# A change to a kernel

A Trainium2 kernel in Tile for eight cores. Each change is traced through the code before it is run; then its result is given, and at the end why.

## The inputs

From the reference program:

~~~python
D_MODEL = 2048
BATCH = 1
SEQ = 256
DEPTH = 1
A_HEADS = 8
A_HEAD_DIM = 128
A_WIDTH = A_HEADS * A_HEAD_DIM
MOBA_BLOCK = 256
MOBA_TOPK = 3
MOBA_Q_CHUNK = 16
ROPE_THETA = 500000.0
ROPE_DIM = A_HEAD_DIM // 4
R_HEADS = 8
R_KEY_DIM = 128
R_VAL_DIM = 128
R_KWIDTH = R_HEADS * R_KEY_DIM
R_VWIDTH = R_HEADS * R_VAL_DIM
R_CHUNK = 64
N_BRANCH = 2
D_FF = 4 * D_MODEL
D_IN = 3 * A_WIDTH + 2 * R_KWIDTH + 2 * R_VWIDTH + N_BRANCH * D_MODEL
EPS = 1e-6
kernel_name = "hybrid_moba_hgrn2_gated_merge_block"
_drawn_inputs = setup_float32
def setup_float32(seed: int = 0) -> dict:
    key = jax.random.key(0)
    ks = jax.random.split(key, 16)
    f32 = jnp.float32
    def nrm(k, shape, fan_in):
        return jax.random.normal(k, shape, f32) * (fan_in ** -0.5)
    def gain(k, shape):
        return 1.0 + 0.02 * jax.random.normal(k, shape, f32)
    return {
        "x": jax.random.normal(ks[0], (BATCH, SEQ, D_MODEL), f32),
        "w_in": nrm(ks[1], (DEPTH, D_MODEL, D_IN), D_MODEL),
        "b_gate": 0.02 * jax.random.normal(ks[2], (DEPTH, N_BRANCH, D_MODEL), f32),
        "attn_norm_g": gain(ks[3], (DEPTH, D_MODEL)),
        "q_norm_g": gain(ks[4], (DEPTH, A_HEAD_DIM)),
        "k_norm_g": gain(ks[5], (DEPTH, A_HEAD_DIM)),
        "hgrn_lb_logits": 0.5 * jax.random.normal(ks[6], (DEPTH + 1, R_KWIDTH), f32),
        "hgrn_out_norm_g": gain(ks[7], (DEPTH, R_VAL_DIM)),
        "w_up_a": nrm(ks[8], (DEPTH, A_WIDTH, D_MODEL), A_WIDTH),
        "w_up_r": nrm(ks[9], (DEPTH, R_VWIDTH, D_MODEL), R_VWIDTH),
        "w_out": nrm(ks[10], (DEPTH, D_MODEL, D_MODEL), D_MODEL),
        "mlp_norm_g": gain(ks[11], (DEPTH, D_MODEL)),
        "w_mlp1": nrm(ks[12], (DEPTH, D_MODEL, D_FF), D_MODEL),
        "w_mlp2": nrm(ks[13], (DEPTH, D_FF, D_MODEL), D_FF),
    }
def setup_float32(seed=0):
    import zlib
    import numpy as np
    out = dict(_drawn_inputs(seed))
    spreads = {}
    factors = {'b_gate': 8.0,
     'attn_norm_g': 7.369,
     'q_norm_g': 8.0,
     'k_norm_g': 8.0,
     'hgrn_lb_logits': 2.976,
     'hgrn_out_norm_g': 31.956,
     'mlp_norm_g': 9.127}
    for name, (base, spread) in spreads.items():
        noise = np.random.default_rng([zlib.crc32(name.encode()), seed]).standard_normal(out[name].shape)
        drawn = base * np.exp(spread * noise) if base else spread * noise
        out[name] = jnp.asarray(drawn.astype(out[name].dtype))
    for name, factor in factors.items():
        out[name] = (out[name] * factor).astype(out[name].dtype)
    return out
def setup_inputs():
    return {k: jnp.asarray(v).astype(jnp.bfloat16) for k, v in setup_float32(0).items()}
~~~

## The kernel

This version passes the check below. Parts that the changes do not touch are left out, as marked.

~~~python
import numpy as np
import concourse.bass as bass
from concourse import mybir
from concourse.libnrt import PhysicalAddress, logical_to_physical_core_id
from concourse.replica_groups import get_dma_mask_from_physical
BF = mybir.dt.bfloat16
F32 = mybir.dt.float32
I8 = mybir.dt.int8
ACT = mybir.ActivationFunctionType
ALU = mybir.AluOpType
AX = mybir.AxisListType
EPS = 1e-6
CORES = ("core_a", "core_b", "hbm")
def input_shard_spec():
    return {
        "w_up_a": (None, None, CORES),
        "w_up_r": (None, None, CORES),
        "w_out": (None, None, CORES),
        "w_mlp1": (None, None, CORES),
        "b_gate": (None, None, CORES),
        "mlp_norm_g": (None, CORES),
        "hgrn_lb_logits": (None, CORES),
    }
P2, P3, P4, P5 = 31.8, 39.0, 45.4, 51.0
P6 = P5 + 16.8
LEVELS = ((23.1, 23.4, 23.75, 24.05, 24.75, 25.05), (23.85, 24.1, 24.5, 24.75, 25.2, 25.52),
          (24.6, 24.95, 25.2, 25.45, 26.3, 28.7421), (25.3, 25.6, 25.62, 25.64, 27.3, 28.7422),
          (25.7, 25.8, 25.82, 25.84, 28.76, 28.9), (26.32, 26.4, 26.42, 26.44, 29.02, 29.06),
          (28.733, 28.745, 28.75, 28.755, 29.07, 29.14), (28.95, 0, 28.97, 0, 29.2, 0))
ON_POOL = (0, 1, 2, 3, 5, 6)
LOADS_C = (19.3, 20.0)
LOADS_GAINS = 21.0
LOADS_G = (22.4, 23.6, 24.45, 24.46)
LOADS_GATE = ((25.9, 27.6), (28.7306, 28.9))
LOADS_UP = (29.18, 29.5)
LOADS_OUT = (36.2, 37.8)
LOADS_W1 = ((40.06, 0, 0, 4), (41.6, 0, 1, 4), (41.7, 0, 2, 4), (44.77, 0, 6, 2), (45.41, 0, 7, 2), (48.39, 1, 0, 4), (50.98, 1, 1, 4), (50.981, 1, 2, 4),
            (50.982, 1, 3, 4), (51.9, 2, 0, 8), (52.1, 2, 1, 8), (52.13, 3, 0, 8), (52.14, 3, 1, 8))
LOADS_W2L = ((53.1, 0, 0), (53.11, 0, 1), (54.1, 1, 0), (54.11, 1, 1), (55.0, 2, 0), (55.1, 2, 1))
FOLD = {(0, 0): 8, (0, 1): 8, (1, 0): 4, (1, 1): 5}
LOADS_W2G = ((69.4, 0, 0), (69.45, 1, 0), (76.2, 0, 1), (78.1, 1, 1))
def _tables():
    pos = np.arange(256, dtype=np.float32)
    inv = (500000.0 ** (-np.arange(0, 32, 2, dtype=np.float32) / 32)).astype(np.float32)
    ang = pos[:, None] * inv[None, :]
    cos = np.cos(ang).astype(np.float32).reshape(2, 128, 16)
    sin = np.sin(ang).astype(np.float32).reshape(2, 128, 16)
    rope = np.concatenate([cos, cos, -sin, sin], axis=2).transpose(1, 0, 2)
    s = np.arange(128)[:, None]
    masks = np.zeros((128, 8, 64), np.int8)
    for l in range(7):
        c = 1 << l
        masks[:, l] = s // c == np.repeat(np.arange(0, 128 // c, 2), c)[None, :]
    return np.ascontiguousarray(rope), masks
def _after(tc, later, first):
    tc.add_manual_dep(
        later.ins, first.ins.name,
        mybir.DependencyInfo(mybir.DependencyClass.Sync, mybir.DependencyReason.DATA),
        reason="a load issued behind an exchange",
    )
def kernel(tc, ins, outs):
    nc = tc.nc
    out = outs[0]
    V, S, G, T = nc.vector, nc.scalar, nc.gpsimd, nc.tensor
    rope_np, masks_np = _tables()
    rope_d = nc.inline_tensor(rope_np)
    masks_d = nc.inline_tensor(masks_np)
    steps = []
    def at(place):
        def add(fn):
            steps.append((place, len(steps), fn))
            return fn
        return add
    last = {}
    def mm(*args, **kw):
        last["pe"] = T.matmul(*args, **kw)
    def paced(place, *loads):
        def run():
            for load in loads:
                _after(tc, load(), last["pe"])
        steps.append((place, len(steps), run))
    def mms(place, calls, each, size=4):
        for i in range(0, len(calls), size):
            def run(part=calls[i:i + size]):
                for args, kw in part:
                    mm(*args(), **kw)
            steps.append((place + i * each, len(steps), run))
    ET = mybir.EngineType
    with tc.manual_schedule(engines={ET.PE, ET.DVE, ET.Activation, ET.Pool, ET.SP}), \
         tc.sbuf_pool(name="cst", bufs=1) as cst, \
         tc.sbuf_pool(name="wts", bufs=1) as wts, \
         tc.sbuf_pool(name="act", bufs=1) as act, \
         tc.sbuf_pool(name="rot", bufs=2) as rot, \
         tc.psum_pool(name="pmm", bufs=4) as pmm, \
         tc.psum_pool(name="psm", bufs=4) as psm:
        def sb(name, shape, dt=BF, pool=None, **kw):
            return (pool or act).tile(shape, dt, name=name, **kw)
        def mm_bank(name, shape):
            return pmm.tile(shape, F32, name=name, tag="mm")
        def sm_bank(name, shape, dt=F32):
            return psm.tile(shape, dt, name=name, tag="sm")
        e1 = [sb(f"e1_{b}", [128, 256]) for b in range(2)]
        r1 = [sb(f"r1_{b}", [128, 8, 256]) for b in range(2)]
        e2 = [sb(f"e2_0", [128, 2, 128]), [sb(f"e2_1{j}", [128, 128]) for j in range(2)]]
        r2 = [[sb(f"r2_0", [128, 8, 2, 128])], [sb(f"r2_1{j}", [128, 8, 128]) for j in range(2)]]
        e3 = [[sb(f"e3_{h}{j}", [128, 128]) for j in range(2)] for h in range(2)]
        r3 = [[sb(f"r3_{h}{j}", [128, 8, 128]) for j in range(2)] for h in range(2)]
        eq = sb("eq", [128, 2], F32)
        rq = sb("rq", [128, 8, 2], F32)
        eu = sb("eu", [128, 2, 256])
        ru = sb("ru", [128, 8, 2, 256])
        r4 = [[sb(f"r4_{h}{c}", [128, 8, 128]) for c in range(2)] for h in range(2)]
        r5 = [[sb(f"r5_{h}{c}", [128, 8, 128]) for c in range(2)] for h in range(2)]
        x1r = sb("x1r", [128, 2, 2, 128])
        rA = sb("rA", [128, 2, 256], F32)
        rB = sb("rB", [128, 2, 258], F32)
        rC = sb("rC", [128, 2, 2, 128])
        shared = [rA, rB, rC] + r1 + r2[0] + r2[1] + r3[0] + r3[1] + [rq, ru, x1r] + r4[0] + r4[1] + r5[0] + r5[1]
        with tc.collective(replica_groups=[list(range(8))], shared_outs=[t[:] for t in shared], sems=len(shared)) as cc:
            sem_of = {id(t): cc.sems[i] for i, t in enumerate(shared)}
            pids = {}
            at(9.2)(lambda: pids.__setitem__("v", nc.vector.partition_id()))
            def pair_swap(dst, src, copy_at, wait_at):
                @at(copy_at)
                def _():
                    own = bass.ds(pids["v"] % 2, 1)
                    V.tensor_copy(dst[:, own], src[:, own])
                at(wait_at)(lambda: cc.wait_inc(sem_of[id(dst)], 16, acquire=[dst[:]]))
            def swap(dst, src):
                for arm in tc.SwitchCoreId([mybir.EngineType.Pool], n=128):
                    me = arm.logical % 2
                    to = PhysicalAddress.from_phys(logical_to_physical_core_id(arm.logical + 1 - 2 * me, arm.node_id_4), node_id=arm.node_id_4)
                    mask = get_dma_mask_from_physical(arm.pa.phys, to.phys)
                    assert mask.bit_count() == 16
                    cc.remote_dma(dst[:, me], src[:, 1 - me], remote_sem=sem_of[id(dst)],
                                  pid=to.pnc, routing_id=to.rid, dma_engine_mask=mask)
            def to_ranks(dst, sends, got):
                for arm in tc.SwitchCoreId([ET.Pool], n=128):
                    rank = arm.logical % 8
                    at_phys = [logical_to_physical_core_id(arm.logical - rank + r, arm.node_id_4) for r in range(8)]
                    for r, d, src in sends(rank):
                        to = PhysicalAddress.from_phys(at_phys[r], node_id=arm.node_id_4)
                        cc.remote_dma(d, src, remote_sem=sem_of[id(dst)], pid=to.pnc, routing_id=to.rid,
                                      dma_engine_mask=get_dma_mask_from_physical(arm.pa.phys, to.phys))
                    n = sum(get_dma_mask_from_physical(at_phys[r], arm.pa.phys).bit_count() for r in got(rank))
                    if n:
                        cc.wait_inc(sem_of[id(dst)], n, acquire=[dst[:]])
            def gather(dst, src, pat="R p a t -> S p R a t"):
                n = cc.remote_dma_broadcast_einops(dst[:], src if isinstance(src, bass.AP) else src[:], remote_sem=sem_of[id(dst)], repeat=pat)
                cc.wait_inc(sem_of[id(dst)], n, acquire=[dst[:]])
            def part(e, h, j):
                return e[h][j][:] if isinstance(e[h], list) else e[h][:, j, :]
            def landed(r, h, k):
                return r[h][k % 2][:, k // 2, :] if len(r[h]) == 2 else r[h][0][:, k // 2, k % 2, :]
            def k_order(r, h):
                return list(range(16)) if len(r[h]) == 1 else list(range(0, 16, 2)) + list(range(1, 16, 2))
            def spread(e, r, h, j):
                if len(r[h]) == 2:
                    gather(r[h][j], e[h][j], "R p t -> S p R t")
                elif j == 1:
                    gather(r[h][0], e[h])
# ... lines 162 to 167 left out
            for c in range(2):
                for h in range(2):
                    nc.sync.dma_start(out=x[h][:, c * 1024:(c + 1) * 1024], in_=ins["x"][0, h * 128:(h + 1) * 128, c * 1024:(c + 1) * 1024])
            pid = nc.sync.partition_id()
            ident = sb("ident", [128, 128], pool=cst)
            G.memset(ident[:], 1.0)
            G.affine_select(out=ident[:], in_=ident[:], compare_op=ALU.is_equal, fill=0.0, base=0, pattern=[[-1, 128]], channel_multiplier=1)
            nc.gpsimd.dma_start(out=vec[16:20, :], in_=ins["b_gate"][0].rearrange("b (k p) -> (b k) p", p=128))
            nc.gpsimd.dma_start(out=vec[20:22, :], in_=ins["hgrn_lb_logits"][:, :])
            nc.gpsimd.dma_start(out=vec[22:23, :], in_=ins["hgrn_out_norm_g"][:, :])
            nc.gpsimd.dma_start(out=vec2[:], in_=ins["mlp_norm_g"][0, :].rearrange("(k p) -> k p", p=128))
            rope = sb("rope", [128, 2, 64], F32, pool=cst)
            identf = sb("identf", [128, 128], F32, pool=cst)
            G.tensor_copy(identf[:], ident[:])
            mhalf = sb("mhalf", [128, 4], F32, pool=cst)
            G.memset(mhalf[:], -0.5)
            ones_b = sb("ones_b", [128, 128], pool=cst)
            G.memset(ones_b[:], 1.0)
            AT = sb("AT", [128, 2, 128])
            G.memset(AT[:], 0.0)
            causal = sb("causal", [128, 128], pool=cst)
            G.memset(causal[:], 0.0)
            G.affine_select(out=causal[:], in_=causal[:], compare_op=ALU.is_ge, fill=-1e30, base=0, pattern=[[-1, 128]], channel_multiplier=1)
            masks = sb("masks", [128, 8, 64], I8, pool=cst)
            diag = sb("diag", [128, 1, 128], I8, pool=cst)
            G.tensor_copy(diag[:, 0, :], ident[:])
            def rsqrt(dst, src, mult, n):
                G.tensor_scalar(dst, src, mult, EPS, ALU.mult, ALU.add)
                G.tensor_tensor(dst, dst, mhalf[:, 0:n], ALU.pow)
            win = ins["w_in"]
            par = pid % 2
            def load_in(dst, col, width, a=0, n=16):
                return nc.sync.dma_start(out=dst[:, a:a + n, :], in_=win[0, a * 128:(a + n) * 128, bass.ds(pid * width + col, width)].rearrange("(k p) c -> p k c", p=128))
            def load_pair(dst, even_col, odd_col, a, n=8):
                c = pid * 128 + even_col + par * (odd_col - 128 - even_col)
                return nc.sync.dma_start(out=dst[:, a * n:(a + 1) * n, :], in_=win[0, a * n * 128:(a + 1) * n * 128, bass.ds(c, 256)].rearrange("(k p) c -> p k c", p=128))
            def load_k(dst, src, a, n=8):
                return nc.sync.dma_start(out=dst[:, a * n:a * n + n, :], in_=src[a * n * 128:(a + 1) * n * 128, :].rearrange("(k p) c -> p k c", p=128))
            wA = sb("wA", [128, 16, 256], pool=wts, tag="w8_0")
            wB = sb("wB", [128, 16, 256], pool=wts, tag="w8_1")
            wC = sb("wC", [128, 16, 256], pool=wts, tag="wig")
            wG = sb("wG", [128, 16, 128], pool=wts)
            wg = [sb(f"wg{b}", [128, 16, 256], pool=wts, tag=f"w8_{2 + b}") for b in range(2)]
            for a in range(4):
                load_pair(wA, 4096, 3072, a, 4)
            for a in range(2):
                load_pair(wB, 0, 1024, a)
            gains = sb("gains", [128, 2, 128], pool=cst)
            def load_gain(j, name):
                return nc.sync.dma_start(out=gains[:, j, :], in_=ins[name][0:1, :].to_broadcast([128, 128]))
            nc.sync.dma_start(out=rope[:], in_=rope_d[:, :, :])
            nc.sync.dma_start(out=masks[:], in_=masks_d[:, :, :])
            load_gain(0, "q_norm_g")
            xo = sb("xo", [128, 2, 256])
            xq = sb("xq", [128, 2, 2, 128])
            wupt = sb("wupt", [128, 2, 8, 256], pool=wts, tag="wup")
            wo = sb("wo", [128, 16, 256], pool=wts)
            w1 = [sb(f"w1_{i}", [128, 16, 256], pool=wts) for i in range(2)]
            up_names = ("w_up_a", "w_up_r")
            def load_up(b):
                return nc.sync.dma_start(out=wupt[:, b], in_=ins[up_names[b]][0].rearrange("(k p) c -> p k c", p=128))
            def load_w1(i, a, n):
                return load_k(w1[i], ins["w_mlp1"][0, :, i * 256:(i + 1) * 256], a, n)
            for a in range(2):
                paced(LOADS_C[a], lambda a=a: load_pair(wC, 5120, 2048, a))
            for q in range(4):
                paced(LOADS_G[q], lambda q=q: load_in(wG, 6144, 128, q * 4, 4))
            for b in range(2):
                for a in range(2):
                    paced(LOADS_GATE[b][a], lambda b=b, a=a: load_in(wg[1 - b], (9216, 7168)[b], 256, a * 8, 8))
            for b in range(2):
                paced(LOADS_UP[b], lambda b=b: load_up(b))
                paced(LOADS_OUT[b], lambda b=b: load_k(wo, ins["w_out"][0], b))
            @at(P2 + 2.9)
            def _():
                pid_s = nc.scalar.partition_id()
                for h in range(2):
                    S.copy(xo[:, h, :], x[h][:, bass.ds(pid_s * 256, 256)])
            @at(P2 + 3)
            def _():
                pid_s = nc.scalar.partition_id()
                for c in range(2):
                    for h in range(2):
                        S.copy(xq[:, c, h], x[h][:, bass.ds(pid_s * 128 + c * 1024, 128)])
            def _():
                pwm = mm_bank("pwm", [128, 256])
                for i in range(14):
                    T.matmul(pwm[:], warm[:, 0:128], warm[:], start=True, stop=True)
            at(9.1)(_)
            banks = {}
            col = sb("col", [128, 32], F32, pool=cst)
            @at(12.3)
            def _():
                pv = sm_bank("pv", [128, 16], BF)
                T.transpose(pv[:], vec[0:16, :], ident[0:16, 0:16])
                V.tensor_copy(col[:, 0:16], pv[:])
            hT = sb("hT", [128, 16, 256])
            ss = sb("ss", [128, 2, 2], F32)
            rs = sb("rs", [128, 2], F32)
            rsh = sb("rsh", [128, 2], F32)
            rs2 = sb("rs2", [128, 2], F32)
            junk = [sb(f"junk{i}", [128, 1032 if i == 1 else 1024], tag=f"j{i}")[:, 0:1024] for i in range(4)]
            hT_place = {(0, 0): 12.7, (0, 1): 13.4, (1, 0): 14.2, (1, 1): 15.0}
            def turn(c, h):
                m = 5 if c == 0 else 6
                k0 = c * 8
                pt = sm_bank("pt", [128, m, 128], BF)
                pu = pmm.tile([128, 8 - m, 128], BF, name="pt2", tag="mm")
                for k in range(8):
                    T.transpose(pt[:, k, :] if k < m else pu[:, k - m, :], x[h][:, (k0 + k) * 128:(k0 + k + 1) * 128], ident[:])
                V.tensor_tensor(hT[:, k0:k0 + m, h * 128:(h + 1) * 128], pt[:],
                                col[:, k0:k0 + m].unsqueeze(2).to_broadcast([128, m, 128]), ALU.mult)
                for k in range(m, 8):
                    S.activation(hT[:, k0 + k, h * 128:(h + 1) * 128], pu[:, k - m, :], ACT.Copy, scale=col[:, k0 + k:k0 + k + 1])
            for (c, h), p in hT_place.items():
                at(p)(lambda c=c, h=h: turn(c, h))
            @at(11.6)
            def _():
                for h in range(2):
                    S.activation(junk[h], x[h][:, 0:1024], ACT.Square, accum_out=ss[:, h, 0:1])
            dg = sb("dg", [128, 2, 2, 128], tag="tgt10")
            @at(16.5)
            def _():
                S.activation(junk[2], x[0][:, 1024:2048], ACT.Square, accum_out=ss[:, 0, 1:2])
                V.scalar_tensor_tensor(junk[3], x[1][:, 1024:2048], 1.0, x[1][:, 1024:2048], ALU.mult, ALU.mult, accum_out=ss[:, 1, 1:2])
                G.tensor_tensor(rs[:], ss[:, :, 0], ss[:, :, 1], ALU.add)
                rsqrt(rs[:], rs[:], 1.0 / 2048, 2)
            @at(19.0)
            def _():
                for h in range(2):
                    V.tensor_scalar(dg[:, 0, h, :], identf[:], rs[:, h:h + 1], None, ALU.mult)
                for h in range(2):
                    V.scalar_tensor_tensor(dg[:, 1, h, :], identf[:], rs[:, h:h + 1], dg[:, 0, h, :], ALU.mult, ALU.subtract)
                G.tensor_scalar(rsh[:], rs[:], 0.5, 0.0, ALU.mult, ALU.add)
                G.tensor_tensor(rs2[:], rs[:], rs[:], ALU.mult)
                G.tensor_scalar(rs2[:], rs2[:], 1.0 / 128, 0.0, ALU.mult, ALU.add)
            RB = sb("RB", [128, 256], F32)
            @at(20.57)
            def _():
                prb = sm_bank("prb", [128, 2, 128])
                for i in range(2):
                    T.matmul(prb[:], ones_b[:], dg[:, i], start=(i == 0), stop=(i == 1))
                S.copy(RB[:], prb[:].rearrange("p h t -> p (h t)"))
            hb = sb("hb", [128, 4], F32, pool=cst)
            lb = sb("lb", [128, 4], F32, pool=cst)
            paced(LOADS_GAINS, lambda: load_gain(1, "k_norm_g"))
            @at(19.45)
            def _():
                pv2 = sm_bank("pv2", [128, 23], BF)
                T.transpose(pv2[:], vec[:], ident[0:23, 0:23])
                banks["pv2"] = pv2
            @at(19.9)
            def _():
                V.tensor_copy(col[:, 16:23], banks["pv2"][:, 16:23])
                V.tensor_tensor(lb[:, 3:4], col[:, 20:21], col[:, 21:22], ALU.subtract)
                S.activation(lb[:, 3:4], lb[:, 3:4], ACT.Tanh, scale=0.5)
                V.tensor_scalar(hb[:], col[:, 16:20], 0.5, None, ALU.mult)
                V.tensor_scalar(lb[:, 0:1], lb[:, 3:4], 0.25, 0.75, ALU.mult, ALU.add)
                V.tensor_scalar(lb[:, 1:2], lb[:, 3:4], -0.25, 0.25, ALU.mult, ALU.add)
                V.tensor_scalar(lb[:, 2:3], lb[:, 3:4], 0.25, -0.25, ALU.mult, ALU.add)
            mg = sb("mg", [128, 2], F32, pool=cst)
            mgh = sb("mgh", [128, 2], F32, pool=cst)
            @at(33.5)
            def _():
                pv3 = sm_bank("pv3", [128, 2], BF)
                T.transpose(pv3[:], vec2[:], ident[0:2, 0:2])
                V.tensor_copy(mg[:], pv3[:])
                V.tensor_scalar(mgh[:], mg[:], 0.5, None, ALU.mult)
            def proj_calls(w, c0, ps, t0=0, n=256, ks=range(16)):
                return [((lambda k=k: (ps(), w[:, k, c0:c0 + 128], hT[:, k, t0:t0 + n])), dict(start=(k == 0), stop=(k == 15))) for k in ks]
            def tok_calls(w, ps, h):
                return [((lambda k=k: (ps(), hT[:, k, h * 128:(h + 1) * 128], w[:, k, :])), dict(start=(k == 0), stop=(k == 15))) for k in range(16)]
            def open_bank(place, key, shape):
                at(place)(lambda: banks.__setitem__(key, mm_bank(key, shape)))
            def bank(key):
                return lambda: banks[key][:]
            sA = sb("sA", [128, 2, 256], F32, tag="j0")
            sB = sb("sB", [128, 2, 258], F32, tag="j1")
            sC = sb("sC", [128, 2, 2, 128], tag="j2")
            for a in range(2):
                open_bank(15.4, f"pA{a}", [128, 256])
                mms(15.5 + a * 1.05, proj_calls(wA, a * 128, bank(f"pA{a}"), ks=range(8)), 0.131)
                mms(17.6 + a * 1.05, proj_calls(wA, a * 128, bank(f"pA{a}"), ks=range(8, 16)), 0.131)
                @at(18.4 + a * 1.05)
                def _(a=a):
                    S.copy(sA[:, a, :], banks[f"pA{a}"][:])
            @at(19.6)
            def _():
                swap(rA, sA)
            pair_swap(rA, sA, 20.5, 21.39)
            for h in range(2):
                open_bank(19.45 + h * 2.65, f"pB{h}", [128, 2, 128])
                mms(19.5 + h * 2.65, tok_calls(wB, bank(f"pB{h}"), h), 0.135)
                def evac(h=h):
                    pB = banks[f"pB{h}"]
                    dst = sB[:, :, h * 128:(h + 1) * 128]
                    S.copy(dst, pB[:])
                    for a in range(2):
                        jk = sb("jk", [128, 128], pool=rot)
                        if h == 0 or a == 0:
                            S.activation(jk[:], pB[:, a, :], ACT.Square, accum_out=sB[:, a, 256 + h:257 + h])
                        else:
                            V.scalar_tensor_tensor(jk[:], pB[:, a, :], 1.0, sB[:, a, h * 128:(h + 1) * 128], ALU.mult, ALU.mult, accum_out=sB[:, a, 256 + h:257 + h])
                at((22.7, 24.45)[h])(evac)
            @at(24.46)
            def _():
                swap(rB, sB)
            pair_swap(rB, sB, 24.97, 25.53)
            for h in range(2):
                open_bank(24.35 + h * 2.65, f"pC{h}", [128, 2, 128])
                mms(24.4 + h * 2.65, tok_calls(wC, bank(f"pC{h}"), h), 0.14)
                @at((26.7, 28.7325)[h])
                def _(h=h):
                    S.activation(sC[:, :, h, :], banks[f"pC{h}"][:], ACT.Copy, scale=rs[:, h:h + 1])
            @at(28.734)
            def _():
                swap(rC, sC)
            pair_swap(rC, sC, 29.061, 29.44)
            tg = sb("tg", [128, 2, 128], F32)
            gg = sb("gg", [128, 2, 128], F32)
            for h in range(2):
                open_bank((28.7304, 28.79)[h], f"pG{h}", [128, 128])
                for i, call in enumerate(tok_calls(wG, bank(f"pG{h}"), h)):
                    mms(((28.7305, 28.7308, 28.732, 28.77), (28.8, 28.81, 29.03, 29.08))[h][i // 4], [call], 0)
                @at((29.15, 29.21)[h])
                def _(h=h):
                    S.activation(tg[:, h, :], banks[f"pG{h}"][:], ACT.Tanh, scale=rsh[:, h:h + 1])
                @at(30.3 + h * 0.01)
                def _(h=h):
                    V.tensor_scalar(gg[:, h, :], tg[:, h, :], 1.0, None, ALU.add)
            f = sb("f", [128, 256], F32)
            KS = sb("KS", [128, 256], F32)
            Q = sb("Q", [128, 256], F32)
            QP = sb("QP", [128, 256], F32)
            tq = sb("tq", [128, 256], F32, tag="tgt11")
            tf = sb("tf", [128, 256], F32, tag="tgt00")
            QKd = sb("QKd", [128, 2, 256])
            tots = sb("tots", [128, 256], F32, tag="tgt01")
            AT7 = sb("AT7", [128, 128])
            @at(21.4)
            def _():
                V.tensor_tensor(rA[:, 0, :], rA[:, 0, :], RB[:], ALU.mult)
                S.activation(tf[:], rA[:, 0, :], ACT.Tanh, scale=0.5)
                V.tensor_tensor(rA[:, 1, :], rA[:, 1, :], RB[:], ALU.mult)
                S.activation(tq[:], rA[:, 1, :], ACT.Tanh, scale=0.5)
                G.tensor_scalar(KS[:], tf[:], lb[:, 2:3], lb[:, 1:2], ALU.mult, ALU.add)
                V.tensor_scalar(f[:], tf[:], lb[:, 1:2], lb[:, 0:1], ALU.mult, ALU.add)
                V.scalar_tensor_tensor(Q[:], tq[:], 1.0, rA[:, 1, :], ALU.add, ALU.mult)
                V.tensor_tensor(QP[:], Q[:], f[:], ALU.mult)
                G.tensor_copy(QKd[:, 0, :], Q[:])
            @at(22.9)
            def _():
                G.tensor_scalar(QKd[:, 1, :], tf[:], lb[:, 2:3], lb[:, 1:2], ALU.mult, ALU.add)
            @at(25.0)
            def _():
                pd = sm_bank("pd", [128, 2, 128])
                for h in range(2):
                    T.matmul(pd[:, h, :], QKd[:, 1, h * 128:(h + 1) * 128], QKd[:, 0, h * 128:(h + 1) * 128], start=True, stop=True)
                banks["pd"] = pd
            at(28.742)(lambda: V.copy_predicated(AT[:], diag[:].to_broadcast([128, 2, 128]), banks["pd"][:]))
            def tot(l):
                if l == 0:
                    return f[:].rearrange("p (b w) -> p b w", w=2)
                n = 256 >> l
                o = 256 - 2 * n
                return tots[:, o:o + n].rearrange("p (b w) -> p b w", w=2)
            def v4(t, c):
                return t[:].rearrange("p (b w c) -> p b w c", w=2, c=c)
            def level(l, cK, gK, cQ, gQ, prod, merge):
                c = 1 << l
                nb = 128 // c
                X = {}
                @at(cK)
                def _():
                    X[0] = sb("X", [128, 256], pool=rot, tag="X", bufs=6)
                    S.copy(v4(X[0], c)[:, :, 0, :], v4(KS, c)[:, :, 0, :])
                at(cQ)(lambda: S.copy(v4(X[0], c)[:, :, 1, :], v4(QP, c)[:, :, 1, :]))
                @at(prod)
                def _():
                    if l == 7:
                        p = sm_bank("pa7", [128, 128])
                        T.matmul(p[:], X[0][:, 0:128], X[0][:, 128:256], start=True, stop=True)
                        S.copy(AT7[:], p[:])
                        return
                    p = sm_bank("pa", [128, 2, 64])
                    for h in range(2):
                        T.matmul(p[:, h, :], X[0][:, h * 128:(h + 1) * 128],
                                 X[0][:, h * 128:(h + 1) * 128].rearrange("p (b w c) -> p b w c", w=2, c=c)[:, :, 1, :], start=True, stop=True)
                    X[1] = p
                if l == 7:
                    return
                @at(gK)
                def _():
                    t = tot(l)
                    V.tensor_tensor(v4(KS, c)[:, :, 0, :], v4(KS, c)[:, :, 0, :], t[:, :, 1:2].to_broadcast([128, nb, c]), ALU.mult)
                    if l < 6:
                        V.tensor_tensor(tot(l + 1).rearrange("p b w -> p (b w)"), t[:, :, 0], t[:, :, 1], ALU.mult)
                @at(gQ)
                def _():
                    E = G if l in ON_POOL else V
                    E.tensor_tensor(v4(QP, c)[:, :, 1, :], v4(QP, c)[:, :, 1, :], tot(l)[:, :, 0:1].to_broadcast([128, nb, c]), ALU.mult)
                def hi(ap):
                    return ap.rearrange("p h (b w c) -> p h b w c", w=2, c=c)[:, :, :, 1, :]
                at(merge)(lambda: V.copy_predicated(
                    hi(AT[:]), masks[:, l:l + 1, :].to_broadcast([128, 2, 64]).rearrange("p h (b c) -> p h b c", c=c),
                    X[1][:].rearrange("p h (b c) -> p h b c", c=c)))
            for l, place in enumerate(LEVELS):
                level(l, *place)
            scale = 128 ** -0.5
            qg = sb("qg", [128, 2, 2, 128], F32)
            rqk = sb("rqk", [128, 2, 2], F32)
# ... lines 479 to 484 left out
            def _():
                V.tensor_tensor(qg[:], rB[:, :, 0:256].rearrange("p j (h d) -> p j h d", h=2), gains[:, 0:2, :].unsqueeze(2).to_broadcast([128, 2, 2, 128]), ALU.mult)
            def tab(lo, n):
                return rope[:, :, lo:lo + n].unsqueeze(1).to_broadcast([128, 2, 2, n])
            for j_ in (1, 0):
                @at(25.54 if j_ else 26.45)
                def _(j=j_):
                    E = V if j else G
                    E.tensor_tensor(rqk[:, j, :], rB[:, j, 256:258], rs2[:], ALU.mult)
                    E.tensor_scalar(rqk[:, j, :], rqk[:, j, :], 1.0, EPS, ALU.mult, ALU.add)
                @at(25.645 if j_ else 26.451)
                def _(j=j_):
                    G.tensor_tensor(rqk[:, j, :], rqk[:, j, :], mhalf[:, 0:2], ALU.pow)
                    if j == 0:
                        G.tensor_tensor(rqk[:, j, :], rqk[:, j, :], rs[:], ALU.mult)
                        G.tensor_scalar(sqr[:], rqk[:, 0, :], scale, 0.0, ALU.mult, ALU.add)
            @at(25.75)
            def _():
                V.tensor_tensor(ra[:], qg[:, :, :, 0:32], tab(0, 32), ALU.mult)
                V.tensor_tensor(rb[:, :, :, 0:16], qg[:, :, :, 16:32], tab(32, 16), ALU.mult)
                V.tensor_tensor(rb[:, :, :, 16:32], qg[:, :, :, 0:16], tab(48, 16), ALU.mult)
            at(25.85)(lambda: V.tensor_tensor(qg[:, :, :, 0:32], ra[:], rb[:], ALU.add))
            @at(28.731)
            def _():
                pq = mm_bank("pq", [128, 256])
                for h in range(2):
                    T.transpose(pq[:, h * 128:(h + 1) * 128], qg[:, 0, h, :], identf[:])
                V.tensor_copy(qkT[:, 0, :], pq[:])
            @at(26.3)
            def _():
                for h in range(2):
                    V.tensor_scalar(qg[:, 1, h, :], qg[:, 1, h, :], rqk[:, 1, h:h + 1], rs[:, h:h + 1], ALU.mult, ALU.mult)
            @at(28.735)
            def _():
                pk = banks["pk"] = mm_bank("pk", [128, 256])
                for h in range(2):
                    T.transpose(pk[:, h * 128:(h + 1) * 128], qg[:, 1, h, :], identf[:])
# ... lines 522 to 525 left out
            for h in range(2):
                n = 128 * (h + 1)
                @at(28.95 + 0.05 * h)
                def _(h=h, n=n):
                    sc = sm_bank("sc", [128, 256])
                    banks[f"sc{h}"] = sc
                    T.matmul(sc[:, 0:n], qkT[:, 0, h * 128:(h + 1) * 128], qkT[:, 1, 0:n], start=True, stop=False, skip_group_check=True)
                    T.matmul(sc[:, n - 128:n], ident[:], causal[:], start=False, stop=True, skip_group_check=True)
                @at(28.955 + 0.05 * h)
                def _(h=h, n=n):
                    sc = banks[f"sc{h}"]
                    V.tensor_reduce(mx[:, h:h + 1], sc[:, 0:n], AX.X, ALU.max)
                    V.scalar_tensor_tensor(nsq[:, h:h + 1], mx[:, h:h + 1], -1.0, sqr[:, h:h + 1], ALU.mult, ALU.mult)
                    S.activation(pr[:, h, 0:n], sc[:, 0:n], ACT.Exp, bias=nsq[:, h:h + 1], scale=sqr[:, h:h + 1], accum_out=ls[:, h:h + 1])
                @at(29.061 + 0.002 * h)
                def _(h=h, n=n):
                    V.reciprocal(ls[:, h:h + 1], ls[:, h:h + 1])
                    V.tensor_scalar(pr[:, h, 0:n], pr[:, h, 0:n], ls[:, h:h + 1], None, ALU.mult)
            prT = sb("prT", [128, 3, 128], tag="prT")
            @at(29.45)
            def _():
                pp = sm_bank("pp", [128, 3, 128], BF)
                T.transpose(pp[:, 0, :], pr[:, 0, 0:128], ident[:])
                T.transpose(pp[:, 1, :], pr[:, 1, 0:128], ident[:])
                T.transpose(pp[:, 2, :], pr[:, 1, 128:256], ident[:])
                V.tensor_copy(prT[:], pp[:])
            @at(29.7)
            def _():
                po = sm_bank("po", [128, 2, 128])
                T.matmul(po[:, 0, :], rC[:, 1, 0, :], prT[:, 0, :], start=True, stop=True)
                T.matmul(po[:, 1, :], rC[:, 1, 0, :], prT[:, 1, :], start=True, stop=False)
                T.matmul(po[:, 1, :], rC[:, 1, 1, :], prT[:, 2, :], start=False, stop=True)
                banks["po"] = po
            at(29.95)(lambda: S.copy(e1[0][:], banks["po"][:].rearrange("p h t -> p (h t)")))
# ... lines 560 to 563 left out
            def _():
                por = sm_bank("por", [128, 2, 128])
                banks["por"] = por
                T.matmul(por[:, 0, :], AT[:, 0, :], rC[:, 0, 0, :], start=True, stop=True)
                T.matmul(por[:, 1, :], AT[:, 1, :], rC[:, 0, 1, :], start=True, stop=False)
                T.matmul(por[:, 1, :], AT7[:], rC[:, 0, 0, :], start=False, stop=True)
            @at(29.9)
            def _():
                por = banks["por"]
                for h in range(2):
                    jk2 = sb("jk2", [128, 128], pool=rot)
                    S.activation(jk2[:], por[:, h, :], ACT.Square, scale=0.5, accum_out=so[:, h:h + 1])
                V.tensor_scalar(ro[:], so[:], 16.0 / 128, 16.0 * EPS, ALU.mult, ALU.add)
                G.tensor_tensor(ro[:], ro[:], mhalf[:, 0:2], ALU.pow)
            @at(30.55)
            def _():
                for h in range(2):
                    V.scalar_tensor_tensor(orn[:, h, :], banks["por"][:, h, :], ro[:, h:h + 1], gg[:, h, :], ALU.mult, ALU.mult)
            @at(35.3)
            def _():
                pot = sm_bank("pot", [128, 2, 128], BF)
                for h in range(2):
                    T.transpose(pot[:, h, :], orn[:, h, :], ident[:])
                V.tensor_scalar(e1[1][:], pot[:].rearrange("p h t -> p (h t)"), col[:, 22:23], None, ALU.mult)
                gather(r1[1], e1[1], "R p t -> S p R t")
            @at(29.96)
            def _():
                gather(r1[0], e1[0], "R p t -> S p R t")
            tgt = {}
            def gate(place, h, b, cuts=None):
                ts = slice(h * 128, (h + 1) * 128)
                key = f"pgt{h}{b}"
                open_bank(cuts[0] - 0.01 if cuts else place - 0.01, key, [128, 2, 128])
                for j in range(2):
                    if cuts:
                        calls = proj_calls(wg[b], j * 128, (lambda j=j: banks[key][:, j, :]), h * 128, 128)
                        for i in range(4):
                            mms(cuts[4 * j + i], calls[4 * i:4 * i + 4], 0)
                        continue
                    mms(place + 1.05 * j, proj_calls(wg[b], j * 128, (lambda j=j: banks[key][:, j, :]), h * 128, 128), 0.066)
                @at(place + 2.15)
                def _():
                    gs = sb("gs", [128, 2, 128], F32, pool=rot)
                    V.tensor_tensor(gs[:], banks[key][:], RB[:, ts].unsqueeze(1).to_broadcast([128, 2, 128]), ALU.mult)
                    t = tgt[h, b] = sb(f"tgt{h}{b}", [128, 2, 128], F32, tag=f"tgt{h}{b}")
                    for j in range(2):
                        S.activation(t[:, j, :], gs[:, j, :], ACT.Tanh, bias=hb[:, 2 * b + j:2 * b + j + 1], scale=0.5)
            gate(P2, 0, 1, (29.18, 29.3, 29.44, 29.445, 29.65, 29.66, 31.0, 31.1))
            gate(P2 + 2.1, 0, 0)
            gate(P2 + 4.2, 1, 0)
            gate(P3 + 2.0, 1, 1)
            def up_merge(place, h):
                ts = slice(h * 128, (h + 1) * 128)
                m = {}
                def branch(b, j):
                    mb = m[b, j] = sb(f"mb{b}{j}", [128, 128], F32, pool=rot, tag=f"mb{b}{j}", bufs=1)
                    pu = mm_bank("pu", [128, 128])
                    for k in range(8):
                        mm(pu[:], wupt[:, b, k, j * 128:(j + 1) * 128], r1[b][:, k, ts], start=(k == 0), stop=(k == 7))
                    V.scalar_tensor_tensor(mb[:], tgt[h, b][:, j, :], 1.0, pu[:], ALU.add, ALU.mult)
                    if (1, j) in m and (0, j) in m:
                        V.tensor_tensor(part(e2, h, j), m[0, j][:], m[1, j][:], ALU.add)
                order = ((0, 0), (0, 1), (1, 0), (1, 1)) if h == 0 else ((0, 0), (1, 0), (0, 1), (1, 1))
                for i, (b, j) in enumerate(order):
                    at(place + 0.525 * i)(lambda b=b, j=j: branch(b, j))
                for j in range(2):
                    at(place + (1.1 if h == 1 and j == 0 else 2.1))(lambda j=j: spread(e2, r2, h, j))
            up_merge(P3, 0)
            up_merge(P3 + 4.2, 1)
            xoTm = sb("xoTm", [128, 2, 256], F32)
            @at(P3 + 5.2)
            def _():
                pxo = sm_bank("pxo", [128, 2, 256], BF)
                for h in range(2):
                    for j in range(2):
                        T.transpose(pxo[:, j, h * 128:(h + 1) * 128], xo[:, h, j * 128:(j + 1) * 128], ident[:])
                for j in range(2):
                    S.activation(xoTm[:, j, :], pxo[:, j, :], ACT.Copy, scale=mg[:, j:j + 1])
            d1T = sb("d1T", [128, 2, 256], tag="j0")
            def out_proj(place, h):
                ts = slice(h * 128, (h + 1) * 128)
                pw = {}
                ks = k_order(r2, h)
                def run(j):
                    pw[j] = mm_bank("pw", [128, 128])
                    for k in ks:
                        mm(pw[j][:], wo[:, k, j * 128:(j + 1) * 128], landed(r2, h, k), start=(k == ks[0]), stop=(k == ks[-1]))
                    V.scalar_tensor_tensor(part(e3, h, j), pw[j][:], mgh[:, j:j + 1], xoTm[:, j, ts], ALU.mult, ALU.add)
                at(place)(lambda: run(0))
                at(place + 1.05)(lambda: run(1))
                for j in range(2):
                    at(place + 1.06 + 0.95 * j)(lambda j=j: spread(e3, r3, h, j))
                @at(place + 2.05)
                def _():
                    for j in range(2):
                        V.tensor_scalar(d1T[:, j, ts], pw[j][:], 0.5, None, ALU.mult)
            out_proj(P4, 0)
            out_proj(P4 + 3.0, 1)
            w1 += [sb(f"w1_{i}", [128, 16, 256], pool=wts, tag=t) for i, t in ((2, "w8_1"), (3, "wig"))]
            w2l = [sb(f"w2l_{i}", [128, 2, 2048], pool=wts, tag=t) for i, t in enumerate(("w8_0", "w8_2", "w8_3"))]
            w2g = sb("w2g", [128, 2, 2, 8, 128], pool=wts, tag="wup")
            def load_w2l(i, a):
                return nc.sync.dma_start(out=w2l[i][:, a, :], in_=ins["w_mlp2"][0, bass.ds(pid * 1024 + 256 + i * 256 + a * 128, 128), :])
            def load_w2g(f, c):
                return nc.sync.dma_start(
                    out=w2g[:, f, c],
                    in_=ins["w_mlp2"][0, :, bass.ds(pid * 128 + c * 1024, 128)].rearrange("(r f p) q -> f p r q", f=8, p=128)[f])
            for p, i, a, n in LOADS_W1:
                paced(p, lambda i=i, a=a, n=n: load_w1(i, a, n))
            for p, i, a in LOADS_W2L:
                paced(p, lambda i=i, a=a: load_w2l(i, a))
            for p, f_, c in LOADS_W2G:
                paced(p, lambda f_=f_, c=c: load_w2g(f_, c))
# ... lines 677 to 681 left out
            def _():
                px1 = sm_bank("px1", [128, 2, 2, 128], BF)
                for j in range(2):
                    for h in range(2):
                        T.transpose(px1[:, j, h, :], d1T[:, j, h * 128:(h + 1) * 128], ident[:])
                S.copy(d1[:], px1[:])
                for h in range(2):
                    V.tensor_tensor(x1[:, h], d1[:, :, h], xo[:, h, :].rearrange("p (j c) -> p j c", j=2), ALU.add)
                    sq = sb("sq", [128, 256], F32, pool=rot, tag="sq", bufs=1)
                    S.activation(sq[:], x1[:, h].rearrange("p j c -> p (j c)"), ACT.Square, accum_out=eq[:, h:h + 1])
                gather(rq, eq, "R p a -> S p R a")
                to_ranks(x1r, lambda s: [((2 * s + j) % 8, x1r[:, s // 4], d1[:, j]) for j in range(2)],
                         lambda r: (r // 2, r // 2 + 4))
            @at(P6 + 5.0)
            def _():
                V.tensor_reduce(r2s[:], rq[:].rearrange("p r h -> p h r"), AX.X, ALU.add)
                V.tensor_scalar(r2s[:], r2s[:], 1.0 / 2048, EPS, ALU.mult, ALU.add)
                V.reciprocal(r2s[:], r2s[:])
                V.tensor_tensor(x1q[:], x1r[:], xq[:], ALU.add)
            ul = sb("ul", [128, 6, 256])
            def up_calls(f, h, ps):
                ks = k_order(r3, h) if f < 2 else list(range(16))
                return [((lambda k=k: (ps(), w1[f // 2][:, k, (f % 2) * 128:(f % 2) * 128 + 128], landed(r3, h, k))),
                         dict(start=(k == ks[0]), stop=(k == ks[-1]))) for k in ks]
            def relu2(dst, ps, n):
                ur = sb(f"ur{n}", [128, n], F32, pool=rot)
                S.activation(ur[:], ps, ACT.Relu)
                V.tensor_tensor(dst, ur[:], ur[:], ALU.mult)
            def half_tile(place, f, h):
                key = f"pm{f}{h}"
                open_bank(place - 0.01, key, [128, 128])
                mms(place, up_calls(f, h, bank(key)), 0.065)
                dst = eu[:, f, :] if f < 2 else ul[:, f - 2, :]
                at(place + 1.04)(lambda: relu2(dst[:, h * 128:(h + 1) * 128], banks[key][:], 128))
            def full_tile(place, f):
                key = f"pm{f}"
                open_bank(place - 0.01, key, [128, 2, 128])
                for h in range(2):
                    mms(place + 1.05 * h, up_calls(f, h, (lambda h=h: banks[key][:, h, :])), 0.065)
                at(place + 2.09)(lambda: relu2(ul[:, f - 2, :], banks[key][:].rearrange("p h t -> p (h t)"), 256))
# ... lines 722 to 727 left out
            def _():
                _after(tc, G.memset(hold[:], 0.0), last["pe"])
                gather(ru, eu)
            e4 = [sb(f"e4_{h}", [128, 2048], tag=f"xe{h}") for h in range(2)]
            def down_local(g, h, n):
                if g == 0:
                    banks["pn", h, n] = (sm_bank if h else mm_bank)("pn", [128, 512])
                pn = banks["pn", h, n]
                for f in (2 * g, 2 * g + 1):
                    mm(pn[:], ul[:, f, h * 128:(h + 1) * 128], w2l[g][:, f % 2, n * 512:(n + 1) * 512], start=(f == 0), stop=(f == 5))
                if g < 2:
                    return
                if n % 2 == 0 or h == 1:
                    S.copy(e4[h][:, n * 512:(n + 1) * 512], pn[:])
                else:
                    V.tensor_copy(e4[h][:, n * 512:(n + 1) * 512], pn[:])
            def alltoall(h, c):
                dst, sem = r4[h][c], sem_of[id(r4[h][c])]
                inc = cc.remote_dma_broadcast_einops(dst[:], e4[h][:, c * 1024:(c + 1) * 1024], remote_sem=sem, rearrange="R p (S q) -> S p R q")
                cc.wait_inc(sem, inc, acquire=[dst[:]])
            for i, (g, h) in enumerate(((0, 0), (0, 1), (1, 0), (2, 0), (1, 1), (2, 1))):
                for n in range(4):
# ... lines 750 to 756 left out
            def down_shared(h, c):
                pz = banks["pz", h, c] = mm_bank("pz", [128, 128])
                n = FOLD[h, c]
                for i in range(16):
                    mm(pz[:], ru[:, i % 8, i // 8, h * 128:(h + 1) * 128], w2g[:, i // 8, c, i % 8, :], start=(i == 0), stop=(i == 15 and n == 8))
            def add_slots(h, c):
                pz, n = banks["pz", h, c], FOLD[h, c]
                for r in range(n, 8):
                    mm(pz[:], ident[:], r4[h][c][:, r, :], start=False, stop=(r == 7))
            reds = {}
            def fold(h, c):
                red = reds[h, c] = sb(f"red{c}", [128, 128], F32, pool=rot, tag=f"mb0{c}", bufs=1)
                V.tensor_reduce(red[:], r4[h][c][:, 0:FOLD[h, c]].rearrange("p r q -> p q r"), AX.X, ALU.add)
            def add_x1(h, c):
                V.scalar_tensor_tensor(xf[:, h, c], reds[h, c][:], r2s[:, h:h + 1], x1q[:, c, h], ALU.mult, ALU.add)
            def finish(h, c):
                V.scalar_tensor_tensor(e5[h][:, c], banks["pz", h, c][:], r2s[:, h:h + 1], xf[:, h, c], ALU.mult, ALU.add)
            pieces = ((0, 0), (0, 1), (1, 0), (1, 1))
            def collect():
                for arm in tc.SwitchCoreId([ET.Pool], n=128):
                    rank = arm.logical % 8
                    at_phys = [logical_to_physical_core_id(arm.logical - rank + r, arm.node_id_4) for r in range(8)]
                    to = PhysicalAddress.from_phys(at_phys[0], node_id=arm.node_id_4)
                    for h, c in pieces:
                        cc.remote_dma(r5[h][c][:, rank, :], e5[h][:, c], remote_sem=sem_of[id(r5[h][c])], pid=to.pnc, routing_id=to.rid,
                                      dma_engine_mask=get_dma_mask_from_physical(arm.pa.phys, to.phys))
                    if rank == 0:
                        n = sum(get_dma_mask_from_physical(p, to.phys).bit_count() for p in at_phys)
                        for h, c in pieces:
                            cc.wait_inc(sem_of[id(r5[h][c])], n, acquire=[r5[h][c][:]])
            def store():
                for arm in tc.SwitchCoreId([ET.SP, ET.Activation], n=128):
                    if arm.logical % 8 == 0:
                        for h, c in pieces:
                            (nc.sync, nc.scalar)[c].dma_start(out=out[0, h * 128:(h + 1) * 128, c * 1024:(c + 1) * 1024], in_=r5[h][c][:].rearrange("p r q -> p (r q)"))
# ... lines 792 to 807 left out
~~~

## The check

Each version is built for the chip and then run in the instruction-level simulator with its race detector on. The run must end, and the outputs must be finite and agree with the reference within bounds. A version can fail by a data race, a semaphore race, a deadlock, NaN or inf, wrong values, a read of memory that it has not written, or a refusal by the build. The simulator fills memory that was never written with NaN and refuses most reads of bytes that still belong to an earlier tile. Tile gives a tile its slot at its first write; tiles of one tag take their slots in the order in which the code first writes them, while other ready work may be reordered; a deadlock over slots is found when the kernel is built.

## Change 1, to the kernel above

~~~diff
--- before.py
+++ after.py
@@ -30,7 +30,7 @@
 ON_POOL = (0, 1, 2, 3, 5, 6)
 LOADS_C = (19.3, 20.0)
 LOADS_GAINS = 21.0
-LOADS_G = (22.4, 23.6, 24.45, 24.46)
+LOADS_G = (22.4, 22.9, 23.6, 23.86)
 LOADS_GATE = ((25.9, 27.6), (28.7306, 28.9))
 LOADS_UP = (29.18, 29.5)
 LOADS_OUT = (36.2, 37.8)
@@ -115,11 +115,13 @@
         rA = sb("rA", [128, 2, 256], F32)
         rB = sb("rB", [128, 2, 258], F32)
         rC = sb("rC", [128, 2, 2, 128])
-        shared = [rA, rB, rC] + r1 + r2[0] + r2[1] + r3[0] + r3[1] + [rq, ru, x1r] + r4[0] + r4[1] + r5[0] + r5[1]
+        rG = sb("rG", [128, 2, 2, 128])
+        shared = [rA, rB, rC, rG] + r1 + r2[0] + r2[1] + r3[0] + r3[1] + [rq, ru, x1r] + r4[0] + r4[1] + r5[0] + r5[1]
         with tc.collective(replica_groups=[list(range(8))], shared_outs=[t[:] for t in shared], sems=len(shared)) as cc:
             sem_of = {id(t): cc.sems[i] for i, t in enumerate(shared)}
             pids = {}
             at(9.2)(lambda: pids.__setitem__("v", nc.vector.partition_id()))
+            at(9.2)(lambda: pids.__setitem__("pe", nc.tensor.partition_id() % 2 * 8))
             def pair_swap(dst, src, copy_at, wait_at):
                 @at(copy_at)
                 def _():
@@ -201,12 +203,14 @@
             def load_pair(dst, even_col, odd_col, a, n=8):
                 c = pid * 128 + even_col + par * (odd_col - 128 - even_col)
                 return nc.sync.dma_start(out=dst[:, a * n:(a + 1) * n, :], in_=win[0, a * n * 128:(a + 1) * n * 128, bass.ds(c, 256)].rearrange("(k p) c -> p k c", p=128))
+            def load_half(dst, col, a, n):
+                return nc.sync.dma_start(out=dst[:, a:a + n, :], in_=win[0, bass.ds(par * 1024 + a * 128, n * 128), bass.ds(pid * 128 - par * 128 + col, 256)].rearrange("(k p) c -> p k c", p=128))
             def load_k(dst, src, a, n=8):
                 return nc.sync.dma_start(out=dst[:, a * n:a * n + n, :], in_=src[a * n * 128:(a + 1) * n * 128, :].rearrange("(k p) c -> p k c", p=128))
             wA = sb("wA", [128, 16, 256], pool=wts, tag="w8_0")
             wB = sb("wB", [128, 16, 256], pool=wts, tag="w8_1")
             wC = sb("wC", [128, 16, 256], pool=wts, tag="wig")
-            wG = sb("wG", [128, 16, 128], pool=wts)
+            wG = sb("wG", [128, 8, 256], pool=wts)
             wg = [sb(f"wg{b}", [128, 16, 256], pool=wts, tag=f"w8_{2 + b}") for b in range(2)]
             for a in range(4):
                 load_pair(wA, 4096, 3072, a, 4)
@@ -231,7 +235,7 @@
             for a in range(2):
                 paced(LOADS_C[a], lambda a=a: load_pair(wC, 5120, 2048, a))
             for q in range(4):
-                paced(LOADS_G[q], lambda q=q: load_in(wG, 6144, 128, q * 4, 4))
+                paced(LOADS_G[q], lambda q=q: load_half(wG, 6144, q * 2, 2))
             for b in range(2):
                 for a in range(2):
                     paced(LOADS_GATE[b][a], lambda b=b, a=a: load_in(wg[1 - b], (9216, 7168)[b], 256, a * 8, 8))
@@ -385,16 +389,24 @@
             pair_swap(rC, sC, 29.061, 29.44)
             tg = sb("tg", [128, 2, 128], F32)
             gg = sb("gg", [128, 2, 128], F32)
+            sG = sb("sG", [128, 2, 2, 128])
+            def half_mm(h, k):
+                lhsT = hT[:, bass.ds(pids["pe"] + k, 1), h * 128:(h + 1) * 128].rearrange("p a t -> p (a t)")
+                mm(banks[f"pG{h}"][:], lhsT, wG[:, k, :].rearrange("p (a c) -> p a c", a=2), start=(k == 0), stop=(k == 7))
             for h in range(2):
-                open_bank((28.7304, 28.79)[h], f"pG{h}", [128, 128])
-                for i, call in enumerate(tok_calls(wG, bank(f"pG{h}"), h)):
-                    mms(((28.7305, 28.7308, 28.732, 28.77), (28.8, 28.81, 29.03, 29.08))[h][i // 4], [call], 0)
-                @at((29.15, 29.21)[h])
+                open_bank((28.7304, 28.79)[h], f"pG{h}", [128, 2, 128])
+                for k in range(8):
+                    at(((28.7305, 28.7308, 28.732, 28.77), (28.8, 28.81, 29.03, 29.08))[h][k // 2])(lambda h=h, k=k: half_mm(h, k))
+                @at((29.15, 29.145)[h])
                 def _(h=h):
-                    S.activation(tg[:, h, :], banks[f"pG{h}"][:], ACT.Tanh, scale=rsh[:, h:h + 1])
-                @at(30.3 + h * 0.01)
-                def _(h=h):
-                    V.tensor_scalar(gg[:, h, :], tg[:, h, :], 1.0, None, ALU.add)
+                    S.activation(sG[:, :, h, :], banks[f"pG{h}"][:], ACT.Copy, scale=rsh[:, h:h + 1])
+            at(29.146)(lambda: swap(rG, sG))
+            pair_swap(rG, sG, 29.46, 29.75)
+            @at(29.9)
+            def _():
+                V.tensor_tensor(tg[:], rG[:, 0], rG[:, 1], ALU.add)
+                S.activation(tg[:], tg[:], ACT.Tanh)
+                V.tensor_scalar(gg[:], tg[:], 1.0, None, ALU.add)
             f = sb("f", [128, 256], F32)
             KS = sb("KS", [128, 256], F32)
             Q = sb("Q", [128, 256], F32)
~~~

### Trace

1. Hunks in order.
 - `LOADS_G` moves the four wG load places to 22.4, 22.9, 23.6, 23.86.
 - `rG` [128, 2, 2, 128] bf16 joins `shared`, with one more semaphore. `pids["pe"]` is a new TensorE value.
 - `load_half` is a new load with two register offsets. `wG` goes from [128, 16, 128] to [128, 8, 256].
 - The paced wG loads call `load_half(wG, 6144, q * 2, 2)`.
 - The `pG0` and `pG1` banks (tag "mm") grow to [128, 2, 128]. `half_mm` replaces `tok_calls`. `sG` is new. The Tanh evacuations become Copy into `sG`. A swap of `rG` and a new tanh step at 29.9 follow.

2. Loads. `wG` holds 8·256 = 2048 elements per partition, as did 16·128, so its slot does not change. For q = 0, a = 0 and n = 2: rows start at par·1024 and there are 256 of them, which gives [p, 2, 256] into `wG[:, 0:2]`. For q = 2, a = 4: rows par·1024 + 512 to + 768. For q = 3, a = 6: the last row is 1024 + 768 + 256 = 2048, which is the end of the matrix. Columns start at 6144 + 128·(pid − par), so core 7 reads 6912 to 7168, the end of the g block. All eight k slices are written, the last at place 23.86, and the first read is at 28.7305. Every byte of `wG` is covered.

3. Does the stationary operand pick matching rows? `pids["pe"]` is `partition_id() % 2 * 8`, set at 9.2, well before 28.73. `hT[:, bass.ds(pids["pe"] + k, 1), ...]` selects tile par·8 + k. Slice k of wG holds rows par·1024 + k·128, the same contraction rows. For k = 0 on an odd core the tile is 8, for k = 4 it is 12, for k = 7 it is 15, inside 16. The offset moves along the free dimension, so partitions still come from dim 0, as the Trainium skill's SBUF page requires. The Trainium skill does not say whether a register offset in a stationary operand is restricted; the address is a multiple of 512 bytes, so it is aligned.

4. Matmul shapes: lhsT [128, 128], rhs [128, 2, 128], output [128, 2, 128] fp32, which is 1 KiB of a 2 KiB bank. `start=(k == 0)` and `stop=(k == 7)` bracket one group per bank. k // 2 indexes four places, so both trips of 8 are ordered: pG0 from 28.7305 to 28.77, pG1 from 28.8 to 29.08.

5. Does tag "mm" (four slots) block? The order around here is pB1, pC0, pC1, pG0, pq, pk, pG1, pgt01. pgt01 opens at 29.17, is first written at 29.18, and can need pG0's slot; pG0's reader is now at 29.15, which comes earlier. pG1 can take pC1's slot, whose reader is at 28.7325. No cycle arises.

6. Swap arithmetic. On core me, `swap` sends `src[:, 1 - me]` into the peer's `dst[:, me]`. The peer therefore fills this core's `rG[:, 1 - me]` with its partial for this core's columns, and `pair_swap` copies `sG[:, me]` into `rG[:, me]`. The sum `rG[:, 0] + rG[:, 1]` is the full contraction. Both partials carry `rsh` = rs/2, so Tanh without a scale gives the former value. `rG` has its own semaphore through `sem_of`, and the wait at 29.75 of 16 matches the asserted 16-engine mask. Nothing else increments it.

7. Readers: `tg` is written at 29.9 after the wait at 29.75, and `gg` is read at 30.55. That order holds on the printed places.

8. Who writes `sG` before the swap reads it? The evacuation places are `@at((29.15, 29.145)[h])`: h = 1 at 29.145 and h = 0 at 29.15. The swap is `at(29.146)(lambda: swap(rG, sG))`. Steps are tuples `(place, len(steps), fn)`. The runner is in lines left out, but paced loads are registered long before their producers with larger places, so registration order could not build the kernel; the places are the order. The sequence is then: 29.145 writes `sG[:, :, 1, :]`, 29.146 sends `sG[:, 1 - me]`, 29.15 writes `sG[:, :, 0, :]`.

9. Does the send avoid h = 0? `src[:, 1 - me]` is [128, 2, 128]: both h = 0 and h = 1. On core 0 that is `sG[:, 1, 0, :]` and `sG[:, 1, 1, :]`. The first 128 columns have no writer earlier in the code. Compare the older exchanges: sB's last evacuation is at 24.45 and its swap at 24.46; sC's is at 28.7325 and its swap at 28.734. Only here does a producer follow the send.

10. Could dependency tracking still put the h = 0 copy first? Dependencies follow the traced order. The later write against the earlier read makes a write-after-read edge, which holds the copy until the DMA has read, the opposite of what is needed. `manual_schedule` names Pool and Activation, so their own queues follow the written order. `sG` has its own name as tag in a bufs=1 pool, with no earlier initialiser, so half of each sent piece is memory never written: NaN in the simulator.

11. Downstream, if the read were let through: the peer's `rG` h = 0 slots carry NaN into `tg`, `gg` and `orn`. The local copy at 29.46 comes after 29.15 and would be sound, so it does not mask this.

12. Weighing. The loads, indices, banks and semaphore close. The send at 29.146 precedes the 29.15 write of half its source, on every core and every schedule. The first thing met should be the remote DMA's read of unwritten `sG` bytes; NaN on the way is the same fault reported later. The forecast is a failure by a read of memory never written.

Verdict before the run: it reads memory that it has not written, or goes out of bounds (chance of passing: 4 in 100).

### Result

The version read memory that it had not written, or went out of bounds.

~~~text
concourse.bass_interp.WorkerFailure: Worker process crashed during simulation: 1 (exit code 1), 2 (exit code 1), 3 (exit code 1), 4 (exit code 1), 5 (exit code 1), 6 (exit code 1), 7 (exit code 1), 8 (exit code 1)
Worker 1 raised RuntimeError: Attempt to read data for sbuf tensor sG_234 (id: 89) accessed memory that's partially uninitialized
(The other workers' errors are in this exception's `raised`, and on stderr.)
~~~

## Trying a fix

Step 8 found it: `swap(rG, sG)` at 29.146 precedes the h = 0 copy at 29.15, so the named tensor `sG_234` is half unwritten on workers 1 to 8. The copy must come first; 29.144 supplies that without moving the send or the h = 1 copy.

~~~diff
--- before.py
+++ after.py
@@ -398,5 +398,5 @@
                 for k in range(8):
                     at(((28.7305, 28.7308, 28.732, 28.77), (28.8, 28.81, 29.03, 29.08))[h][k // 2])(lambda h=h, k=k: half_mm(h, k))
-                @at((29.15, 29.145)[h])
+                @at((29.144, 29.145)[h])
                 def _(h=h):
                     S.activation(sG[:, :, h, :], banks[f"pG{h}"][:], ACT.Copy, scale=rsh[:, h:h + 1])
~~~

Both copies into `sG` now stand in the code before the send, which then waits for both. `pG0` has its last matmul at 28.77, so the earlier copy waits on nothing new and frees its bank sooner; no byte or semaphore is added. What the crash may have hidden is the landing in `rG`, its local copy and bf16 rounding of the partial sums. These match the `rC` exchange, so a pass is likely. Chance of passing: 90 in 100.

The patched version passed the check.

The run confirms that one place number cures the fault: both halves of `sG` are written before the send, and no part of the change is given up. It was not run on a chip. The forecast's "These match the `rC` exchange" is false for the rounding of partial sums: `sC` carries full sums over 16 k slices, and only `sG` carries halves of a sum. No other printed place needs mending.

## Why change 1 failed

Dependencies follow the written order: a send waits for the writes to its source that stand before it in the code, and a later write only waits for the send. The message reports a read of `sG` bytes that were not yet written; the place numbers give the order. Before the change each half's Tanh read its own bank straight into `tg` on the same core, so no send depended on the order of the two halves.

A chip would be harmed: the peer would add whatever those SBUF bytes held into `tg`, and wrong gates would follow (not run).

The trace in hindsight. The forecast was right. Steps 8, 9 and 10 decided it, and they hold. Two steps are false in a detail that does not touch the forecast. Step 3 calls the address a multiple of 512 bytes, but for h = 1 the slice that starts at `h * 128` adds 256 bytes; the operand is still aligned for bf16. Step 6 says that Tanh without a scale gives the former value, but `sG` and `rG` are bf16, so both partials are rounded before they are added; the patched version passes with that rounding, within the bounds. Step 8 inferred the sorting of `steps`, whose code is left out; the runs agree with it, since the patched version changes only a place. The patched version keeps the register-offset stationary operand of step 3, which settles it for the build and the simulator only.

To carry over. When a change adds an exchange whose source is written by several placed steps, compare the place of each writing step, for every loop index, with the place of the send, and check which slices the send covers.
